# A change to a kernel

A Trainium2 kernel in Tile for eight cores. Each change is traced through the code before it is run; then its result is given, and at the end why.

## The inputs

From the reference program:

~~~python
D_MODEL = 1024
BATCH = 1
SEQ = 512
DEPTH = 1
DEC_BATCH = 1
DEC_SEQ = 1024
PAST_LEN = 128
D_MIX = D_MODEL
D_HYENA = D_MIX // 2
D_RET = D_MIX - D_HYENA
HYENA_ORDER = 2
N_RET_HEADS = 4
RET_HEAD_DIM = D_RET // N_RET_HEADS
RET_CHUNK = 128
D_FF = 2816
FILT_EMB = 33
FILT_BANDS = (FILT_EMB - 1) // 2
FILT_HIDDEN = 64
ROPE_BASE = 10000.0
NORM_EPS = 1e-6
HYENA_TARGET = 1e-2
FAST_DECAY_PCT = 0.3
SLOW_DECAY_PCT = 1.5
D_IN = (HYENA_ORDER + 1) * D_HYENA + 4 * D_RET
kernel_name = 'hybrid_hyena_retention_encoder'
~~~

The reference program's inputs, by name, type and shape, before any split over the cores:

~~~text
x_prompt: bfloat16 [1, 512, 1024]
x_sample: bfloat16 [1, 1024, 1024]
ffn1_pre_g: bfloat16 [1, 1024]
ffn1_w1: bfloat16 [1, 1024, 2816]
ffn1_w3: bfloat16 [1, 1024, 2816]
ffn1_w2: bfloat16 [1, 2816, 1024]
ffn1_post_g: bfloat16 [1, 1024]
mix_pre_g: bfloat16 [1, 1024]
w_in: bfloat16 [1, 1024, 3584]
short_w: bfloat16 [1, 3, 1536]
short_b: bfloat16 [1, 1536]
filt_w1: bfloat16 [1, 33, 64]
filt_b1: bfloat16 [1, 64]
filt_w2: bfloat16 [1, 64, 64]
filt_b2: bfloat16 [1, 64]
filt_w3: bfloat16 [1, 64, 64]
filt_b3: bfloat16 [1, 64]
filt_w4: bfloat16 [1, 64, 2048]
filt_freq: bfloat16 [1, 64]
hyena_bias: bfloat16 [1, 2, 512]
ret_log_decay_f: bfloat16 [1, 4]
ret_log_decay_b: bfloat16 [1, 4]
w_out: bfloat16 [1, 1024, 1024]
mix_post_g: bfloat16 [1, 1024]
ffn2_pre_g: bfloat16 [1, 1024]
ffn2_w1: bfloat16 [1, 1024, 2816]
ffn2_w3: bfloat16 [1, 1024, 2816]
ffn2_w2: bfloat16 [1, 2816, 1024]
ffn2_post_g: bfloat16 [1, 1024]
~~~

## The kernel

This version passes the check below. Parts that the changes do not touch are left out, as marked.

~~~python
import math
from contextlib import ExitStack
import ml_dtypes
import numpy as np
import concourse.bass as bass
import concourse.tile as tile
from concourse import mybir
from concourse.libnrt import ArmIdentity
from concourse.kernels.custom_comms.operand import get_peer_info
from concourse.kernels.custom_comms.mesh import (
    tile_mesh_allgather_device,
    tile_mesh_alltoall_device,
)
BF = mybir.dt.bfloat16
I32 = mybir.dt.int32
F32 = mybir.dt.float32
AF = mybir.ActivationFunctionType
OP = mybir.AluOpType
GROUPS = [list(range(8))]
EPS = 1e-6
D = 1024
FF = 2816
NFT = FF // 128
NT = 192
ALL8 = ("core_a", "core_b", "hbm")
MAGIC = 12582912.0
LNEXP = "natural_log_exp_and_others"
ACT = mybir.EngineType.Activation
def input_shard_spec():
    return {
        "x_prompt": (None, ALL8, None),
        "x_sample": (None, ALL8, None),
        "hyena_bias": (None, None, ALL8),
        "ret_log_decay_f": (None, ("core_a", "core_b")),
        "ret_log_decay_b": (None, ("core_a", "core_b")),
    }
def _bf(a):
    return np.ascontiguousarray(np.asarray(a, dtype=np.float32).astype(ml_dtypes.bfloat16))
def _f32(a):
    return np.ascontiguousarray(np.asarray(a, dtype=np.float32))
def _dft(L):
    H = L // 2
    n = np.arange(H) + 0.5
    m = {}
    for par, nm in ((0, "E"), (1, "O")):
# ... lines 46 to 50 left out
    T = H // 128
    def pack(ms):
        a = np.stack(ms)
        return a.reshape(4, T, 128, H).transpose(2, 0, 1, 3).reshape(128, 4 * T * H)
    return pack([m[o] for o in order]), pack([m[o].T for o in order])
def _tables():
# ... lines 57 to 71 left out
        be = (np.cos(phi) - np.sin(phi)).reshape(-1, 128)
# ... lines 73 to 78 left out
    for j in range(6):
        L = 1024 if j < 4 else 512
# ... lines 81 to 113 left out
def kernel(tc, ins, outs):
    nc = tc.nc
    pid = nc.partition_id()
    PE, V, S, G, SP = nc.tensor, nc.vector, nc.scalar, nc.gpsimd, nc.sync
# ... lines 118 to 120 left out
    with order, stack, nc.allow_non_contiguous_dma(reason="small vectors"):
        P = stack.enter_context(tc.sbuf_pool(name="persist", bufs=1))
        W = stack.enter_context(tc.sbuf_pool(name="wts", bufs=8))
        N = stack.enter_context(tc.sbuf_pool(name="norm", bufs=2))
# ... lines 125 to 127 left out
        def mmt(shape, dt=F32):
            return psM.tile(shape, dt, name="mm", tag="m")
        def flt(shape, dt=F32):
            return psS.tile(shape, dt, name="fl", tag="s")
        def acct(shape):
            return psA.tile(shape, F32, name="acc", tag="a")
        def sst(shape=(128, NT)):
            return psS.tile(list(shape), F32, name="ss", tag="s")
        def wt(shape):
            return W.tile(shape, BF, name="w", tag="w")
        xs = P.tile([128, D], BF, name="xs", tag="xs")
        xp = P.tile([64, D], BF, name="xp", tag="xp")
        mats = P.tile([128, 768], BF, name="mats")
        ident, anti, swp, ones, mean10, mean7 = (mats[:, i * 128 : (i + 1) * 128] for i in range(6))
        A = stack.enter_context(tc.sbuf_pool(name="act", bufs=4))
        class Ffn:
            def __init__(self, nm, wt):
                self.wt = wt
                self.w1 = ins[nm + "_w1"][0].rearrange("(k p) f -> p k f", p=128)
                self.w3 = ins[nm + "_w3"][0].rearrange("(k p) f -> p k f", p=128)
                self.w2 = ins[nm + "_w2"][0].rearrange("(f p) d -> p f d", p=128)
                self.xg = self.rs = None
                self.Y = [acct([128, 2, NT]) for _ in range(4)]
                self.pend = []
                self.w = {}
            def down(self):
                f, a, w2c, j = self.pend.pop(0)
                for dk in range(8):
                    PE.matmul(
                        self.Y[dk // 2][:, dk % 2, :],
                        w2c[:, j, dk * 128 : (dk + 1) * 128],
                        a[:],
                        start=(f == 0 and dk % 2 == 0),
                        stop=(f == NFT - 1),
                        skip_group_check=True,
                    )
            def load(self, c, part):
                if part == 0:
                    self.w[c] = [self.wt([128, 8, 256]), self.wt([128, 8, 256]), self.wt([128, 2, D])]
                if part < 2:
                    src = (self.w1, self.w3)[part][:, :, c * 256 : (c + 1) * 256]
                else:
                    src = self.w2[:, 2 * c : 2 * c + 2, :]
                SP.dma_start(out=self.w[c][part][:], in_=src)
            def chunk(self, c):
                if c not in self.w:
                    for part in range(3):
                        self.load(c, part)
                for j in range(2):
                    self.tile(c, j)
            def tile(self, c, j):
                w1c, w3c, w2c = self.w[c]
                ps = mmt([128, 2, NT])
                for i, w in enumerate((w1c, w3c)):
                    for k in range(8):
                        PE.matmul(ps[:, i, :], w[:, k, j * 128 : (j + 1) * 128], self.xg[:, k, :], start=(k == 0), stop=(k == 7))
                t1 = A.tile([128, NT], F32, name="t1", tag="t1")
                V.tensor_tensor(t1[:], ps[:, 0, :], self.rs[:], OP.mult)
                s = A.tile([128, NT], BF, name="s", tag="s")
                S.activation(s[:], t1[:], AF.Silu)
                a = A.tile([128, NT], BF, name="a", tag="a")
                V.tensor_tensor(a[:], ps[:, 1, :], s[:], OP.mult)
                self.pend.append((2 * c + j, a, w2c, j))
                if len(self.pend) > 2:
                    self.down()
            def finish(self):
                preload(self.pend[-1][1])
                for dk in range(8):
                    for f, a, w2c, j in self.pend:
                        PE.matmul(
                            self.Y[dk // 2][:, dk % 2, :],
                            w2c[:, j, dk * 128 : (dk + 1) * 128],
                            a[:],
                            start=False,
                            stop=(f == NFT - 1),
                            skip_group_check=True,
                        )
        gst0 = P.tile([8, 128], BF, name="gst0")
        gst = P.tile([40, 128], BF, name="gst")
        gst2 = P.tile([16, 128], BF, name="gst2")
        brow = P.tile([1, 192], BF, name="brow")
        ctab = P.tile([128, 486], F32, name="ctab")
        rot = ctab[:, 0:384].rearrange("p (a b) -> p a b", a=2)
        coef, misc, sel = ctab[:, 384:420], ctab[:, 420:422], ctab[:, 422:486]
        lgt = P.tile([128, 2], BF, name="lgt")
        hbr = P.tile([1, 2, 64], BF, name="hbr")
        wst = ExitStack()
        W1 = wst.enter_context(tc.sbuf_pool(name="wts1", bufs=13))
        Q = wst.enter_context(tc.sbuf_pool(name="filt", bufs=1))
        win = Q.tile([128, 12, 64], F32, name="win")
        zf = Q.tile([66, 2, 768], BF, name="zf", tag="gp")
        fw1 = Q.tile([66, 128], BF, name="fw1")
        fw2 = Q.tile([128, 128], BF, name="fw2")
        fw3 = Q.tile([128, 128], BF, name="fw3")
        fw4 = Q.tile([128, 2, 256], BF, name="fw4")
        def wt1(shape):
            return W1.tile(shape, BF, name="w1", tag="w1")
        names = ["ffn1_pre_g", "ffn1_post_g", "mix_pre_g", "mix_post_g", "ffn2_pre_g", "ffn2_post_g"]
        S.dma_start(out=mats[:, 0:128], in_=tab["mats"][:, 0:128])
        SP.dma_start(out=xs[:], in_=ins["x_sample"][0])
        SP.dma_start(out=xp[:], in_=ins["x_prompt"][0])
        S.dma_start(out=gst0[:], in_=ins[names[0]][0].rearrange("(a b) -> a b", b=128))
        S.dma_start(out=mats[:, 128:768], in_=tab["mats"][:, 128:768])
        for i, n in enumerate(names[1:]):
            G.dma_start(out=gst[8 * i : 8 * i + 8, :], in_=ins[n][0].rearrange("(a b) -> a b", b=128))
        epsb = P.tile([128, 1], F32, name="epsb")
        one1 = P.tile([128, 1], F32, name="one1")
        dum = P.tile([128, 1], F32, name="dum")
# ... lines 236 to 241 left out
        wz = P.tile([128, 512], BF, name="wz", tag="sq")
# ... lines 243 to 248 left out
        def later(out, in_):
            tiny.append((out, in_))
# ... lines 251 to 259 left out
        for t, n in ((fw2, "filt_w2"), (fw3, "filt_w3")):
            for h in range(2):
                later(t[h * 64 : h * 64 + 64, h * 64 : h * 64 + 64], ins[n][0])
        later(lgt[:, 0:1], ins["ret_log_decay_f"][0:1, 0:1].broadcast_to([128, 1]))
        later(lgt[:, 1:2], ins["ret_log_decay_b"][0:1, 0:1].broadcast_to([128, 1]))
        later(hbr[:], ins["hyena_bias"][:, :, :])
        for c in range(4):
# ... lines 267 to 274 left out
        G.dma_start(out=ctab[:], in_=tab["ctab"][bass.ds(pid, 1), :, :].rearrange("o p a -> (o p) a"))
        G.dma_start(out=win[:], in_=tab["win"][bass.ds(pid, 1), :, :].rearrange("o p (a b) -> (o p) a b", a=12))
# ... lines 277 to 283 left out
        xT = P.tile([128, 8, NT], F32, name="xT")
        idf = P.tile([128, 128], F32, name="idf")
        onef = P.tile([128, 128], F32, name="onef")
        G.memset(onef[:], 1.0)
        G.tensor_copy(idf[:], ident)
        gT = P.tile([128, 72], F32, name="gT")
# ... lines 290 to 292 left out
        def rstd_row(out, x, floor):
            l = N.tile([128, NT], F32, name="ln", tag="ln")
            S.activation(l[:], x, AF.Ln, bias=floor)
            S.activation(out, l[:], AF.Exp, scale=-0.5)
        def preload(like):
            with tc.manual_schedule(engines={ACT}):
                S.copy(dum[0 : like.shape[0], :], like[:, 0:1])
                S.preload_act_table_set(LNEXP)
        def tok_sums(ss, sq, k):
            PE.matmul(ss[:], mean10, sq[:, k, :], start=(k == 0), stop=(k == 7))
        def rms(ss, tagn):
            rs = P.tile([128, NT], F32, name="rs" + tagn)
            es = P.tile([128, NT], F32, name="es" + tagn)
            rstd_row(rs[:], ss, epsb[:])
            V.tensor_scalar(es[:], ss, EPS, EPS, OP.add, OP.mult)
            return rs, es
        def first_norm():
            xg = P.tile([128, 8, NT], BF, name="xg1", tag="xg")
            sq = P.tile([128, 8, NT], BF, name="sq1", tag="sq")
            ss = sst()
            for k in range(8):
                ps = psA.tile([128, NT], BF, name="tp", tag="a") if k % 2 else mmt([128, NT], BF)
                PE.transpose(ps[:, 0:128], xs[:, k * 128 : (k + 1) * 128], ident)
                PE.transpose(ps[:, 128:192], xp[:, k * 128 : (k + 1) * 128], ident[0:64, 0:64])
                V.tensor_scalar(xg[:, k, :], ps[:], gT[:, k : k + 1], None, OP.mult)
                S.activation(sq[:, k, :], ps[:], AF.Square)
                if k % 2 == 0:
                    V.tensor_copy(xT[:, k, :], ps[:])
                else:
                    S.copy(xT[:, k, :], ps[:])
                tok_sums(ss, sq, k)
            rs, es = rms(ss[:], "1")
            return xg, rs, es
        def prenorm(x, gcol, tagn):
            xg = P.tile([128, 8, NT], BF, name="xg" + tagn, tag="xg")
            sq = P.tile([128, 8, NT], BF, name="sq" + tagn, tag="sq")
            ss = sst()
            for k in range(8):
                S.activation(xg[:, k, :], x[:, k, :], AF.Copy, scale=gT[:, gcol + k : gcol + k + 1])
                if k in (0, 2, 4):
                    G.tensor_tensor(sq[:, k, :], x[:, k, :], x[:, k, :], OP.mult)
                else:
                    S.activation(sq[:, k, :], x[:, k, :], AF.Square)
                tok_sums(ss, sq, k)
            rs, es = rms(ss[:], tagn)
            return xg, rs, es
        def postnorm(Y, x, g, es, tagn):
            sq = P.tile([128, 8, NT], BF, name="sqp" + tagn, tag="sq")
            ss = sst()
            for b in range(4):
                o = sq[:, 2 * b : 2 * b + 2, :]
                S.activation(o, Y[b][:], AF.Square)
                for j in range(2):
                    k = 2 * b + j
                    tok_sums(ss, sq, k)
            sc = N.tile([128, NT], F32, name="sc", tag="sc")
            if es is not None:
                x2 = N.tile([128, NT], F32, name="x2", tag="x2")
                V.tensor_tensor(x2[:], ss[:], es, OP.add)
                rstd_row(sc[:], x2[:], 0.0)
            else:
                rstd_row(sc[:], ss[:], epsb[:])
            for k in range(8):
                t = N.tile([128, NT], F32, name="t", tag="t")
                V.scalar_tensor_tensor(t[:], Y[k // 2][:, k % 2, :], g[:, k : k + 1], sc[:], OP.mult, OP.mult)
                (V if k % 2 == 0 else G).tensor_tensor(x[:, k, :], x[:, k, :], t[:], OP.add)
        xg1, rs1, es1 = first_norm()
        ffn1.xg, ffn1.rs = xg1, rs1
        lg = P.tile([128, 2], F32, name="lg")
        g05 = P.tile([128, 16], F32, name="g05")
        frq = P.tile([128, 1], F32, name="frq")
        bfr = P.tile([128, 3], F32, name="bfr")
        dsc = P.tile([128, 9, 64], BF, name="dsc")
        TS = P.tile([128, 1920], BF, name="TS", tag="xs")
        TP = P.tile([64, 960], BF, name="TP", tag="xp")
        KT = P.tile([128, 2, 2, 12, 64], BF, name="KT")
        FW = P.tile([128, 10240], BF, name="FW")
        def fview(t, T):
            base, H = (0, 512) if T == 4 else (8192, 256)
            return t[:, base : base + 4 * T * H].rearrange("p (m t h) -> p m t h", m=4, t=T)
        sdg = [wt([128, 6, 256]) for _ in range(2)]
        def side():
# ... lines 375 to 389 left out
            for li, w in enumerate((fw1, fw2, fw3)):
                yield
                y = Q.tile([128, 768], F32, name="fy", tag="fy")
# ... lines 393 to 397 left out
                kk = Q.tile([128, 768], F32, name="fk", tag="fk")
# ... lines 399 to 401 left out
                hi = Q.tile([128, 768], BF, name="fhi", tag="fhi%d" % (li % 2))
                if li < 2:
                    S.activation(kk[:], y[:], AF.Sin, scale=two_pi)
                    lo = Q.tile([128, 768], BF, name="flo", tag="flo")
# ... lines 406 to 412 left out
            hw = Q.tile([128, 12, 4, 64], BF, name="hw", tag="hw")
            ab = Q.tile([128, 12, 256], BF, name="ab", tag="ab")
            for j in range(6):
# ... lines 416 to 419 left out
                for gr in range(2):
                    V.tensor_tensor(
                        hw[:, 2 * j + gr], ps[:, gr], win[:, 2 * j + gr, :].unsqueeze(1).broadcast_to([128, 4, 64]), OP.mult
                    )
                S.activation(ab[:, 2 * j : 2 * j + 2, :], hw[:, 2 * j : 2 * j + 2].rearrange("p a b c -> p a (b c)"), AF.Abs)
            for (j0, j1, sc) in ((0, 8, 1.0 / 4096), (8, 12, 1.0 / 2048)):
# ... lines 426 to 437 left out
                rn = Q.tile([128, 2], F32, name="rn", tag="rn")
                V.reciprocal(rn[:], ss[:])
                V.tensor_scalar(rn[:], rn[:], sc, None, OP.mult)
                dgr = Q.tile([128, 256], F32, name="dgr", tag="dgr")
# ... lines 442 to 445 left out
                rnw = Q.tile([128, 256], F32, name="rnw", tag="rnw")
                S.copy(rnw[:], rps[:])
                for jj in range(j0, j1, 2):
                    hj = hw[:, jj : jj + 2].rearrange("p a b c -> p a (b c)")
                    (G if jj % 4 else V).tensor_tensor(hj, hj, rnw[:].unsqueeze(1).broadcast_to([128, 2, 256]), OP.mult)
                row = hw[0:1, j0].rearrange("p (o d) c -> p o d c", d=2)
                V.scalar_tensor_tensor(row[:, :, 0, :], hbr[:], sc, row[:, :, 0, :], OP.mult, OP.add)
                V.memset(row[:, :, 1, :], 0.0)
            yield
            gp = Q.tile([128, 12, 2, 2, 64], BF, name="gp", tag="gp")
            hv = hw[:].rearrange("p j (o d) c -> p j o d c", d=2)
            V.tensor_tensor(gp[:, :, 0], hv[:, :, :, 0, :], hv[:, :, :, 1, :], OP.add)
            G.tensor_tensor(gp[:, :, 1], hv[:, :, :, 0, :], hv[:, :, :, 1, :], OP.subtract)
            gv = gp[:].rearrange("p (j g) a o c -> p j g (a o c)", g=2)
            sd = sdg
            V.tensor_tensor(sd[0][:], gv[:, :, 0, :], gv[:, :, 1, :], OP.add)
            G.tensor_tensor(sd[1][:], gv[:, :, 0, :], gv[:, :, 1, :], OP.subtract)
        steps = side()
        for c in range(11):
# ... lines 465 to 470 left out
            for j in range(2):
                ffn1.tile(c, j)
                if c >= 1:
                    next(steps, None)
        for _ in steps:
            pass
        ffn1.finish()
        postnorm(ffn1.Y, xT, g05[:, 0:8], es1[:], "1")
        xg2, rs2, es2 = prenorm(xT, 16, "2")
        for (T, j0, kt0) in ((4, 0, 0), (2, 4, 8)):
            fv = fview(FW, T)
            for eo in range(2):
                for kt in range(T):
# ... lines 484 to 494 left out
                    m = A.tile([128, 2, 192], F32, name="mk", tag="mk", bufs=2)
# ... lines 496 to 508 left out
        M = mst.enter_context(tc.sbuf_pool(name="mix", bufs=1, reuse_waits="tile"))
        IW = M.tile([128, 10240], BF, name="IW")
        win_ = ins["w_in"][0].rearrange("(k p) c -> p k c", p=128)
        sendH = M.tile([128, 8, 576], BF, name="sendH", tag="c1")
        recvH = M.tile([128, 8, 576], BF, name="recvH", tag="c2")
        rs2b = rs2[:].unsqueeze(1).broadcast_to([128, 2, NT])
        xst = ExitStack()
        WX = xst.enter_context(tc.sbuf_pool(name="wtsx", bufs=7, reuse_waits="tile"))
        def win_cols(c0):
            if 1536 <= c0 < 1536 + 7 * 256:
                w = WX.tile([128, 8, 256], BF, name="wx", tag="wx")
            else:
                w = wt([128, 8, 256])
            SP.dma_start(out=w[:], in_=win_[:, :, c0 : c0 + 256])
            return w
        def proj(w, j):
            ps = acct([128, NT])
            for k in range(8):
                PE.matmul(ps[:], w[:, k, j * 128 : (j + 1) * 128], xg2[:, k, :], start=(k == 0), stop=(k == 7))
            return ps
        hw_ = [win_cols(c * 256) for c in range(6)]
        for i in range(5):
            SP.dma_start(out=IW[:, i * 2048 : (i + 1) * 2048], in_=tab["dft_i"][:, i * 2048 : (i + 1) * 2048])
        rw = [win_cols(1536 + c * 256) for c in range(8)]
        for m in range(12):
            ps = proj(hw_[m // 2], m % 2)
            pr = m % 4
            V.tensor_tensor(
                sendH[:, 2 * pr : 2 * pr + 2, (m // 4) * NT : (m // 4 + 1) * NT],
                ps[:].unsqueeze(1).broadcast_to([128, 2, NT]),
                rs2b,
                OP.mult,
            )
        tile_mesh_alltoall_device(tc, recvH[:], sendH[:], replica_groups=GROUPS)
        nlb = A.tile([128, 1], F32, name="nlb", tag="nlb", bufs=1)
        V.tensor_scalar(nlb[:], lg[:, 1:2], -1.0, None, OP.mult)
        for (tl, np_, w, off, sh, col) in ((TS, 128, 960, 896, 64, 0), (TP, 64, 960, 448, 32, 1)):
            m = misc[0:np_, col : col + 1]
            bb = A.tile([128, 2], F32, name="bb", tag="bb%d" % col, bufs=1)
            V.tensor_scalar(bb[:, 0:1], lg[:, 0:1], misc[:, col : col + 1], None, OP.mult)
            V.tensor_scalar(bb[:, 1:2], nlb[:], misc[:, col : col + 1], None, OP.mult)
            a0, a1 = off - sh, off + np_
            for c0 in range(0, tl.shape[1], 960):
                io = W.tile([128, 1024], F32, name="io", tag="w")
                io = io[0:np_, 0:960]
                G.iota(io, [[1, 960]], base=c0 - off, channel_multiplier=-1, allow_small_or_imprecise_dtypes=True)
                e0, e1 = min(max(a0 - c0, 0), 960), min(max(a1 - c0, 0), 960)
                o = tl[:, c0 : c0 + 960]
                if e0 > 0:
                    S.activation(o[:, 0:e0], io[:, 0:e0], AF.Exp, scale=nlb[0:np_, :], bias=bb[0:np_, 1:2])
                if e1 < 960:
                    S.activation(o[:, e1:960], io[:, e1:960], AF.Exp, scale=lg[0:np_, 0:1], bias=bb[0:np_, 0:1])
                if e1 > e0:
                    d = A.tile([128, 2, 192], F32, name="dd", tag="mk", bufs=2)
                    d1, d2 = d[0:np_, 0, 0 : e1 - e0], d[0:np_, 1, 0 : e1 - e0]
                    V.tensor_scalar(d1, io[:, e0:e1], m, 0.0, OP.add, OP.max)
                    V.tensor_scalar(d2, io[:, e0:e1], m, 0.0, OP.add, OP.min)
                    V.tensor_scalar(d2, d2, nlb[0:np_, :], None, OP.mult)
                    V.scalar_tensor_tensor(d1, d1, lg[0:np_, 0:1], d2, OP.mult, OP.add)
                    S.activation(o[:, e0:e1], d1, AF.Exp)
        sendR = M.tile([128, 8, 640], BF, name="sendR", tag="c3")
        recvR = M.tile([128, 8, 640], BF, name="recvR")
        G.memset(sendR[64:128, :, 512:640], 0.0)
        rt = M.tile([128, 4, NT], F32, name="rt", tag="rt")
        V.tensor_tensor(rt[:, 0], rot[:, 0], rs2[:], OP.mult)
        V.tensor_tensor(rt[:, 1], rot[:, 1], rs2[:], OP.mult)
        for i in range(2):
            V.scalar_tensor_tensor(rt[:, 2 + i], rt[:, i], 128.0**-0.5, rs2[:], OP.mult, OP.mult)
        def rot_in(qk, h):
            ps = proj(rw[2 * qk + h // 2], h % 2)
            ab2 = A.tile([128, 2, NT], BF, name="rab", tag="rab", bufs=3)
            V.tensor_tensor(ab2[:], ps[:].unsqueeze(1).broadcast_to([128, 2, NT]), rt[:, 2 * qk : 2 * qk + 2], OP.mult)
            return ab2
        def rot_out(qk, h, ab2):
            ps2 = mmt([128, NT])
            PE.matmul(ps2[:], ident, ab2[:, 0], start=True, stop=False)
            PE.matmul(ps2[:], swp, ab2[:, 1], start=False, stop=True)
            if qk == 0:
                S.copy(sendR[:, 2 * h : 2 * h + 2, 0:64], ps2[:, 0:128].rearrange("p (a b) -> p a b", a=2))
                S.copy(sendR[:, 2 * h : 2 * h + 2, 64:96], ps2[:, 128:192].rearrange("p (a b) -> p a b", a=2))
            else:
                S.copy(sendR[:, 2 * h : 2 * h + 2, 192:384], ps2[:].unsqueeze(1).broadcast_to([128, 2, NT]))
        prev = None
        for qk in range(2):
            for h in range(4):
                cur = (qk, h, rot_in(qk, h))
                if prev:
                    rot_out(*prev)
                prev = cur
        rot_out(*prev)
        wv = rw[4:6]
        for (o, n, c0, np_) in ((0, 128, 384, 128), (128, 64, 512, 64)):
            ps = mmt([128, 512])
            for hh in range(2):
                for k in range(8):
                    PE.matmul(
                        ps[0:np_, hh * 256 : hh * 256 + 256], xg2[:, k, o : o + n], wv[hh][:, k, :], start=(k == 0), stop=(k == 7)
                    )
            for pr in range(2):
                S.copy(
                    sendR[0:np_].rearrange("p (h a) f -> p h a f", a=2)[:, :, pr, c0 : c0 + 128],
                    ps[0:np_, :].rearrange("p (h e) -> p h e", h=4),
                )
        for h in range(4):
            ps = proj(rw[6 + h // 2], h % 2)
            t1 = A.tile([128, NT], F32, name="t1", tag="t1")
            V.tensor_tensor(t1[:], ps[:], rs2[:], OP.mult)
            S.activation(sendR[:, 2 * h : 2 * h + 2, 96:160], t1[:, 0:128].rearrange("p (a b) -> p a b", a=2), AF.Silu)
            S.activation(sendR[:, 2 * h : 2 * h + 2, 160:192], t1[:, 128:192].rearrange("p (a b) -> p a b", a=2), AF.Silu)
        tile_mesh_alltoall_device(tc, recvR[:], sendR[:], replica_groups=GROUPS)
        wo = []
        wout = ins["w_out"][0].rearrange("(k p) d -> p k d", p=128)
        for i in range(4):
            w = wt([128, 2, D])
            SP.dma_start(out=w[:], in_=wout[:, 2 * i : 2 * i + 2, :])
            wo.append(w)
        xst.close()
        H = mst.enter_context(tc.sbuf_pool(name="hy", bufs=1, reuse_waits="tile"))
        uA = M.tile([128, 2, 3, 772], BF, name="uA", tag="c1")
# ... lines 628 to 638 left out
        Z = M.tile([128, 12, 192], BF, name="Z")
        sendY = M.tile([128, 8, NT], BF, name="sendY", tag="c3")
        recvY = M.tile([128, 8, NT], BF, name="recvY", tag="c2")
        sendO = M.tile([128, 8, 96], BF, name="sendO")
        recvO = M.tile([128, 8, 96], BF, name="recvO")
        def shortconv(T):
            u = uS if T == 4 else uP
            z0 = 0 if T == 4 else 8
            for ab_ in range(2):
                for i0 in range(0, T, 2):
                    ps = mmt([128, 2, 192])
                    for i in (i0, i0 + 1):
                        pv = ps[:, i - i0]
                        PE.matmul(pv, ones[0:1, :], brow[:], start=(i == i0), stop=False, skip_group_check=True)
                        for s in range(3):
                            b = i * 128 + (s if ab_ == 0 else 2 - s)
                            for i3 in range(3):
                                PE.matmul(
                                    pv[:, i3 * 64 : i3 * 64 + 64],
                                    u[:, ab_, i3, b : b + 128],
                                    dsc[:, 3 * i3 + s, :],
                                    start=False,
                                    stop=(s == 2),
                                    skip_group_check=True,
                                )
                    z = z0 + ab_ * T + i0
                    S.copy(Z[:, z : z + 2, :], ps[:])
                    yield
        def fold(T, a, b):
            sd = H.tile([128, 2, T, 64], BF, name="sd", tag="sdz%d" % T)
            V.tensor_tensor(sd[:, 0], a, b, OP.add)
            V.tensor_tensor(sd[:, 1], a, b, OP.subtract)
            return sd
        def hyena(T, sd):
            z0, kt0 = (0, 0) if T == 4 else (8, 8)
            fv, iv = fview(FW, T), fview(IW, T)
            psum = acct if T == 4 else flt
            for o in range(2):
                pk = []
                both = flt([128, 2, 2 * T, 64]) if T == 2 else None
                for pm in range(2):
                    ps = both[:, pm] if T == 2 else acct([128, 2 * T, 64])[:]
                    for eo in range(2):
                        for kt in range(T):
                            for nt in range(T):
                                PE.matmul(
                                    ps[:, eo * T + kt, :],
                                    fv[:, 2 * pm + eo, nt, kt * 128 : (kt + 1) * 128],
                                    sd[:, (eo + pm) % 2, nt, :],
                                    start=(nt == 0),
                                    stop=(nt == T - 1),
                                )
                    if T == 4:
                        b = H.tile([128, 2 * T, 64], BF, name="pm", tag="pm%d" % pm)
                        S.copy(b[:], ps)
                        pk.append(b[:])
                        yield
                if T == 2:
                    b = H.tile([128, 2, 2 * T, 64], BF, name="pmb", tag="pmb")
                    S.copy(b[:], both[:])
                    pk = [b[:, 0], b[:, 1]]
                    yield
                kr, ki = KT[:, 0, o, kt0 : kt0 + 2 * T, :], KT[:, 1, o, kt0 : kt0 + 2 * T, :]
                t = H.tile([128, 4, 2 * T, 64], BF, name="tk", tag="tk%d" % T, bufs=1)
                y = H.tile([128, 2, 2 * T, 64], BF, name="yk", tag="yk%d" % T, bufs=1)
# ... lines 704 to 728 left out
                e = H.tile([128, T, 64], BF, name="ev", tag="ev%d" % T)
                S.copy(e[:], ps[:, 0])
                yield
                yy = H.tile([128, 2, T, 64], BF, name="yy", tag="yy%d" % T)
                V.tensor_tensor(yy[:, 0], ps[:, 1], e[:], OP.add)
                V.scalar_tensor_tensor(yy[:, 1], ps[:, 1], -1.0, e[:], OP.mult, OP.add)
                yv = yy[:].rearrange("p a t c -> p (a t) c")
                gate = Z[:, z0 : z0 + 2 * T, 64 * (o + 1) : 64 * (o + 2)]
                if o == 0:
                    zz = H.tile([128, 2 * T, 64], BF, name="zz", tag="zz%d" % T)
                    V.tensor_tensor(zz[:], yv, gate, OP.mult)
                    sd = fold(T, zz[:, 0:T], zz[:, T : 2 * T])
                else:
                    zz = H.tile([128, 2 * T, 2, 64], BF, name="zd", tag="zd%d" % T, bufs=1)
                    for u in range(2):
                        V.tensor_tensor(zz[:, :, u, :], yv, gate, OP.mult)
                yield
            if T == 2:
                both = flt([128, 2, 2, 128])
            for ab_ in range(2):
                ps = acct([128, 4, 128])[:] if T == 4 else both[:, ab_]
                for i in range(T):
                    PE.matmul(
# ... lines 752 to 757 left out
                if T == 4:
                    S.copy(sendY[:, 4 * ab_ : 4 * ab_ + 4, 0:128], ps)
            if T == 2:
                S.copy(sendY[:, :, 128:192], both[:].rearrange("p a i (r t) -> p (a i r) t", r=2))
            yield
        class Ret:
            def __init__(self, T):
                big = T == 4
                self.n, self.kv = (64, 128) if big else (32, 64)
                self.q0, self.k0, self.v0 = (0, 192, 384) if big else (64, 320, 512)
                self.g0, self.c0 = (96, 0) if big else (160, 64)
                self.tab = TS if big else TP
                self.big = big
                self.sc, self.sm = {}, {}
                self.o = None
            def score(self, r):
                n, kv = self.n, self.kv
                ps = flt([kv, 8, n]) if not self.big and r % 2 else mmt([kv, 8, n])
                PE.matmul(ps[:], recvR[:, r, self.k0 : self.k0 + kv], recvR[:, :, self.q0 : self.q0 + n], start=True, stop=True)
                self.sc[r] = ps
            def mask(self, r):
                n, kv = self.n, self.kv
                sm = H.tile([kv, 8, n], BF, name="sm", tag="sm%d" % n, bufs=3)
                c0 = (7 - r) * kv
                m = self.tab[:, c0 : c0 + 8 * kv].rearrange("p (a b) -> p a b", b=kv)[:, :, 0:n]
                src = self.sc.pop(r)
                eng = V
                if r % 2:
                    eng = G
                    b = H.tile([kv, 8, n], BF, name="sb", tag="sb%d" % n, bufs=2)
                    S.copy(b[:], src[:])
                    src = b
                eng.tensor_tensor(sm[:], src[:], m, OP.mult)
                self.sm[r] = sm
            def out(self, r):
                if self.o is None:
                    self.o = mmt([128, 8 * self.n])
                PE.matmul(
                    self.o[:],
                    recvR[0 : self.kv, r, self.v0 : self.v0 + 128],
                    self.sm.pop(r)[:].rearrange("p a b -> p (a b)"),
                    start=(r == 0),
                    stop=(r == 7),
                )
            def square(self):
                n = self.n
                self.sq = H.tile([128, 8 * n], BF, name="rsq", tag="rsq%d" % n)
                S.activation(self.sq[:], self.o[:], AF.Square)
            def norm(self):
                n = self.n
                ss = flt([128, 8 * n])
                PE.matmul(ss[:], mean7, self.sq[:], start=True, stop=True)
                self.sd = rsd[:, 0:512] if self.big else rsd[:, 512:768]
                S.activation(self.sd, ss[:], AF.Ln, bias=epsb[:])
                S.activation(self.sd, self.sd, AF.Exp, scale=-0.5)
            def gate(self):
                n = self.n
                og = H.tile([128, 8 * n], BF, name="rog", tag="rog%d" % n)
                V.tensor_tensor(og[:], self.o[:], self.sd, OP.mult)
                V.tensor_tensor(
                    sendO[:, :, self.c0 : self.c0 + n],
                    og[:].rearrange("p (a b) -> p a b", a=8),
                    recvR[:, :, self.g0 : self.g0 + n],
                    OP.mult,
                )
        rsd = M.tile([128, 768], F32, name="rsd", tag="rt")
        yR = M.tile([128, 4, NT], BF, name="yR")
        yT = M.tile([128, 4, NT], BF, name="yT")
        with tc.manual_schedule(engines={mybir.EngineType.PE, mybir.EngineType.DVE, ACT}):
            first = lambda T, z: fold(T, Z[:, z : z + T, 0:64], Z[:, z + T : z + 2 * T, 0:64])
            for _ in shortconv(4):
                pass
            sc2 = shortconv(2)
            next(sc2)
            h4 = hyena(4, first(4, 0))
            preload(sendR[:, 0, 96:192])
            next(h4)
            next(h4)
            next(sc2)
            rS, rP = Ret(4), Ret(2)
            rS.score(0)
            rS.score(1)
            next(h4)
            next(h4)
            h2 = hyena(2, first(2, 8))
            do = {"4": lambda: next(h4), "2": lambda: next(h2)}
            plan = "m0 m1 4 2 o0 s2 o1 s3 m3 4 2 m2 4 4 2 o2 s4 o3 s5 m5 4 4 2 m4 4 2 o4 s6 o5 s7 m7 4 2 m6 4 2 o6 o7 2 2"
            for w in plan.split():
                if w in do:
                    do[w]()
                else:
                    {"s": rS.score, "m": rS.mask, "o": rS.out}[w[0]](int(w[1]))
            tile_mesh_alltoall_device(tc, recvY[:], sendY[:], replica_groups=GROUPS)
            rP.score(0)
            rP.score(1)
            rS.square()
            rP.mask(0)
            rP.mask(1)
            rP.score(2)
            rP.score(3)
            rP.mask(2)
            rP.mask(3)
            rS.norm()
            for r in range(0, 8, 2):
                rP.out(r)
                rP.out(r + 1)
                if r < 4:
                    for q in (r + 4, r + 5):
                        rP.score(q)
                        rP.mask(q)
                if r == 2:
                    rS.gate()
            rP.square()
            rP.norm()
            V.tensor_copy(yT[0:64], recvY[0:64].rearrange("p (k a) f -> p k a f", a=2)[:, :, 0, :])
            V.tensor_copy(yT[64:128], recvY[64:128].rearrange("p (k a) f -> p k a f", a=2)[:, :, 1, :])
            rP.gate()
            tile_mesh_alltoall_device(tc, recvO[:], sendO[:], replica_groups=GROUPS)
            ry = recvO[:].rearrange("p (h a) f -> p h a f", a=2)
            for (o, n, c0) in ((0, 64, 0), (64, 32, 128)):
                V.tensor_copy(yR[:, :, c0 : c0 + 2 * n].rearrange("p h (a b) -> p h a b", a=2), ry[:, :, :, o : o + n])
            Y2 = [acct([128, 2, NT]) for _ in range(4)]
            for k, dk in [(k, dk) for k in range(4) for dk in range(8)] + [(k, dk) for dk in range(8) for k in range(4, 8)]:
                PE.matmul(
                    Y2[dk // 2][:, dk % 2, :],
                    wo[k // 2][:, k % 2, dk * 128 : (dk + 1) * 128],
                    yT[:, k, :] if k < 4 else yR[:, k - 4, :],
                    start=(k == 0 and dk % 2 == 0),
                    stop=(k == 7),
                    skip_group_check=True,
                )
        mst.close()
        F = stack.enter_context(tc.sbuf_pool(name="fin", bufs=1, reuse_waits="tile"))
        postnorm(Y2, xT, gT[:, 24:32], None, "m")
        xg3, rs3, es3 = prenorm(xT, 32, "3")
        ffn2 = Ffn("ffn2", wt)
        ffn2.xg, ffn2.rs = xg3, rs3
        xts = F.tile([128, D], F32, name="xts")
        xtp = F.tile([64, D], F32, name="xtp")
        est = F.tile([128, 2], F32, name="est")
# ... lines 898 to 902 left out
        for c in range(11):
            ffn2.chunk(c)
            if c < 2:
# ... lines 906 to 910 left out
                for k in range(4):
                    PE.transpose(ps[:, k * 128 : (k + 1) * 128], xT[:, 4 * c + k, 128:192], idf[:])
                S.copy(xtp[:, c * 512 : (c + 1) * 512], ps[:])
        ffn2.finish()
        home = {(a.node_id_4, a.logical): a.pa for a in (ArmIdentity(k, n=512) for k in range(512))}
        sF = F.tile([128, D], BF, name="sF")
        pF = F.tile([64, D], BF, name="pF")
        oS = F.tile([128, 8, D], BF, name="oS")
        oP = F.tile([64, 8, D], BF, name="oP")
# ... lines 920 to 923 left out
        gY = P.tile([128, 8, NT], BF, name="gY", tag="xg")
        sqf = P.tile([128, 8, NT], BF, name="sqf", tag="sq")
# ... lines 926 to 935 left out
        scf = F.tile([128, 2], F32, name="scf")
        for i, n in ((0, 128), (1, 64)):
            V.tensor_tensor(scf[0:n, i : i + 1], ssf[0:n, i : i + 1], est[0:n, i : i + 1], OP.add)
            S.activation(scf[0:n, i : i + 1], scf[0:n, i : i + 1], AF.Ln)
            S.activation(scf[0:n, i : i + 1], scf[0:n, i : i + 1], AF.Exp, scale=-0.5)
        with tc.collective(replica_groups=GROUPS, shared_outs=[oS[:], oP[:]], sems=3) as cc:
            pieces = []
            for h in range(2):
# ... lines 944 to 954 left out
            for arm in tc.SwitchCoreId([mybir.EngineType.Pool], n=512):
                r = arm.logical % 8
                me = (arm.node_id_4, arm.logical)
                to = get_peer_info(arm.pa, home[(arm.node_id_4, arm.logical - r)])
                for i, (o, src, c0, c1) in enumerate(pieces):
                    cc.remote_dma(
                        o[:, r, c0:c1], src[:, c0:c1], remote_sem=cc.sems[i],
                        pid=to.peer_pid, routing_id=to.peer_routing_id, dma_engine_mask=to.peer_dma_mask,
                    )
                if r == 0:
                    inc = 0
                    for q in range(8):
                        src_pa = home[(arm.node_id_4, arm.logical + q)]
                        inc += get_peer_info(src_pa, arm.pa).peer_dma_mask.bit_count()
                    for i, (o, src, c0, c1) in enumerate(pieces):
                        cc.wait_inc(cc.sems[i], inc, acquire=[o[:, :, c0:c1]])
        ov = outs[1][0].rearrange("(r p) d -> p r d", p=128)
        for h in range(2):
# ... lines 973 to 975 left out
~~~

## The check

Each version is built for the chip and then run in the instruction-level simulator with its race detector on. The run must end, and the outputs must be finite and agree with the reference within bounds. A version can fail by a data race, a semaphore race, a deadlock, NaN or inf, wrong values, a read of memory that it has not written, or a refusal by the build. The simulator fills memory that was never written with NaN and refuses most reads of bytes that still belong to an earlier tile. Tile gives a tile its slot at its first write; tiles of one tag take their slots in the order in which the code first writes them, while other ready work may be reordered; a deadlock over slots is found when the kernel is built.

## Change 1, to the kernel above

~~~diff
--- before.py
+++ after.py
@@ -513,9 +513,9 @@
         recvH = M.tile([128, 8, 576], BF, name="recvH", tag="c2")
         rs2b = rs2[:].unsqueeze(1).broadcast_to([128, 2, NT])
         xst = ExitStack()
-        WX = xst.enter_context(tc.sbuf_pool(name="wtsx", bufs=7, reuse_waits="tile"))
+        WX = xst.enter_context(tc.sbuf_pool(name="wtsx", bufs=6, reuse_waits="tile"))
         def win_cols(c0):
-            if 1536 <= c0 < 1536 + 7 * 256:
+            if 1536 <= c0 < 1536 + 6 * 256:
                 w = WX.tile([128, 8, 256], BF, name="wx", tag="wx")
             else:
                 w = wt([128, 8, 256])
@@ -566,9 +566,9 @@
                     V.tensor_scalar(d2, d2, nlb[0:np_, :], None, OP.mult)
                     V.scalar_tensor_tensor(d1, d1, lg[0:np_, 0:1], d2, OP.mult, OP.add)
                     S.activation(o[:, e0:e1], d1, AF.Exp)
-        sendR = M.tile([128, 8, 640], BF, name="sendR", tag="c3")
-        recvR = M.tile([128, 8, 640], BF, name="recvR")
-        G.memset(sendR[64:128, :, 512:640], 0.0)
+        sendR = M.tile([128, 8, 544], BF, name="sendR", tag="c3")
+        recvR = M.tile([128, 8, 544], BF, name="recvR")
+        G.memset(sendR[64:128, :, 416:544], 0.0)
         rt = M.tile([128, 4, NT], F32, name="rt", tag="rt")
         V.tensor_tensor(rt[:, 0], rot[:, 0], rs2[:], OP.mult)
         V.tensor_tensor(rt[:, 1], rot[:, 1], rs2[:], OP.mult)
@@ -587,7 +587,7 @@
                 S.copy(sendR[:, 2 * h : 2 * h + 2, 0:64], ps2[:, 0:128].rearrange("p (a b) -> p a b", a=2))
                 S.copy(sendR[:, 2 * h : 2 * h + 2, 64:96], ps2[:, 128:192].rearrange("p (a b) -> p a b", a=2))
             else:
-                S.copy(sendR[:, 2 * h : 2 * h + 2, 192:384], ps2[:].unsqueeze(1).broadcast_to([128, 2, NT]))
+                S.copy(sendR[:, 2 * h : 2 * h + 2, 96:288], ps2[:].unsqueeze(1).broadcast_to([128, 2, NT]))
         prev = None
         for qk in range(2):
             for h in range(4):
@@ -597,7 +597,7 @@
                 prev = cur
         rot_out(*prev)
         wv = rw[4:6]
-        for (o, n, c0, np_) in ((0, 128, 384, 128), (128, 64, 512, 64)):
+        for (o, n, c0, np_) in ((0, 128, 288, 128), (128, 64, 416, 64)):
             ps = mmt([128, 512])
             for hh in range(2):
                 for k in range(8):
@@ -609,12 +609,6 @@
                     sendR[0:np_].rearrange("p (h a) f -> p h a f", a=2)[:, :, pr, c0 : c0 + 128],
                     ps[0:np_, :].rearrange("p (h e) -> p h e", h=4),
                 )
-        for h in range(4):
-            ps = proj(rw[6 + h // 2], h % 2)
-            t1 = A.tile([128, NT], F32, name="t1", tag="t1")
-            V.tensor_tensor(t1[:], ps[:], rs2[:], OP.mult)
-            S.activation(sendR[:, 2 * h : 2 * h + 2, 96:160], t1[:, 0:128].rearrange("p (a b) -> p a b", a=2), AF.Silu)
-            S.activation(sendR[:, 2 * h : 2 * h + 2, 160:192], t1[:, 128:192].rearrange("p (a b) -> p a b", a=2), AF.Silu)
         tile_mesh_alltoall_device(tc, recvR[:], sendR[:], replica_groups=GROUPS)
         wo = []
         wout = ins["w_out"][0].rearrange("(k p) d -> p k d", p=128)
@@ -764,8 +758,8 @@
             def __init__(self, T):
                 big = T == 4
                 self.n, self.kv = (64, 128) if big else (32, 64)
-                self.q0, self.k0, self.v0 = (0, 192, 384) if big else (64, 320, 512)
-                self.g0, self.c0 = (96, 0) if big else (160, 64)
+                self.q0, self.k0, self.v0 = (0, 96, 288) if big else (64, 224, 416)
+                self.c0 = 0 if big else 64
                 self.tab = TS if big else TP
                 self.big = big
                 self.sc, self.sm = {}, {}
@@ -812,72 +806,47 @@
                 S.activation(self.sd, self.sd, AF.Exp, scale=-0.5)
             def gate(self):
                 n = self.n
-                og = H.tile([128, 8 * n], BF, name="rog", tag="rog%d" % n)
-                V.tensor_tensor(og[:], self.o[:], self.sd, OP.mult)
                 V.tensor_tensor(
                     sendO[:, :, self.c0 : self.c0 + n],
-                    og[:].rearrange("p (a b) -> p a b", a=8),
-                    recvR[:, :, self.g0 : self.g0 + n],
+                    self.o[:].rearrange("p (a b) -> p a b", a=8),
+                    self.sd.rearrange("p (a b) -> p a b", a=8),
                     OP.mult,
                 )
+        sil = H.tile([128, 4, NT], BF, name="sil")
+        def out_gate(h):
+            ps = proj(rw[6 + h // 2], h % 2)
+            t1 = A.tile([128, NT], F32, name="t1", tag="t1")
+            V.tensor_tensor(t1[:], ps[:], rs2[:], OP.mult)
+            S.activation(sil[:, h, :], t1[:], AF.Silu)
         rsd = M.tile([128, 768], F32, name="rsd", tag="rt")
         yR = M.tile([128, 4, NT], BF, name="yR")
         yT = M.tile([128, 4, NT], BF, name="yT")
         with tc.manual_schedule(engines={mybir.EngineType.PE, mybir.EngineType.DVE, ACT}):
             first = lambda T, z: fold(T, Z[:, z : z + T, 0:64], Z[:, z + T : z + 2 * T, 0:64])
+            S.copy(dum[0:64, :], sendR[0:64, 7, 416:417])
+            S.preload_act_table(AF.Silu)
             for _ in shortconv(4):
                 pass
             sc2 = shortconv(2)
             next(sc2)
             h4 = hyena(4, first(4, 0))
-            preload(sendR[:, 0, 96:192])
-            next(h4)
-            next(h4)
-            next(sc2)
             rS, rP = Ret(4), Ret(2)
-            rS.score(0)
-            rS.score(1)
-            next(h4)
-            next(h4)
-            h2 = hyena(2, first(2, 8))
-            do = {"4": lambda: next(h4), "2": lambda: next(h2)}
-            plan = "m0 m1 4 2 o0 s2 o1 s3 m3 4 2 m2 4 4 2 o2 s4 o3 s5 m5 4 4 2 m4 4 2 o4 s6 o5 s7 m7 4 2 m6 4 2 o6 o7 2 2"
-            for w in plan.split():
-                if w in do:
-                    do[w]()
-                else:
-                    {"s": rS.score, "m": rS.mask, "o": rS.out}[w[0]](int(w[1]))
-            tile_mesh_alltoall_device(tc, recvY[:], sendY[:], replica_groups=GROUPS)
-            rP.score(0)
-            rP.score(1)
-            rS.square()
-            rP.mask(0)
-            rP.mask(1)
-            rP.score(2)
-            rP.score(3)
-            rP.mask(2)
-            rP.mask(3)
-            rS.norm()
-            for r in range(0, 8, 2):
-                rP.out(r)
-                rP.out(r + 1)
-                if r < 4:
-                    for q in (r + 4, r + 5):
-                        rP.score(q)
-                        rP.mask(q)
-                if r == 2:
-                    rS.gate()
-            rP.square()
-            rP.norm()
-            V.tensor_copy(yT[0:64], recvY[0:64].rearrange("p (k a) f -> p k a f", a=2)[:, :, 0, :])
-            V.tensor_copy(yT[64:128], recvY[64:128].rearrange("p (k a) f -> p k a f", a=2)[:, :, 1, :])
-            rP.gate()
-            tile_mesh_alltoall_device(tc, recvO[:], sendO[:], replica_groups=GROUPS)
-            ry = recvO[:].rearrange("p (h a) f -> p h a f", a=2)
-            for (o, n, c0) in ((0, 64, 0), (64, 32, 128)):
-                V.tensor_copy(yR[:, :, c0 : c0 + 2 * n].rearrange("p h (a b) -> p h a b", a=2), ry[:, :, :, o : o + n])
-            Y2 = [acct([128, 2, NT]) for _ in range(4)]
-            for k, dk in [(k, dk) for k in range(4) for dk in range(8)] + [(k, dk) for dk in range(8) for k in range(4, 8)]:
+            ch = {4: h4}
+            def start2():
+                ch[2] = hyena(2, first(2, 8))
+            def put_gate(h):
+                out_gate(h)
+                if h == 3:
+                    preload(sil[:, 3, :])
+            def send():
+                tile_mesh_alltoall_device(tc, recvY[:], sendY[:], replica_groups=GROUPS)
+            def take():
+                for a in range(2):
+                    V.tensor_copy(yT[64 * a : 64 * a + 64], recvY[64 * a : 64 * a + 64].rearrange("p (k a) f -> p k a f", a=2)[:, :, a, :])
+            Y2 = []
+            def w_out(k, dk):
+                if not Y2:
+                    Y2.extend(acct([128, 2, NT]) for _ in range(4))
                 PE.matmul(
                     Y2[dk // 2][:, dk % 2, :],
                     wo[k // 2][:, k % 2, dk * 128 : (dk + 1) * 128],
@@ -886,6 +855,31 @@
                     stop=(k == 7),
                     skip_group_check=True,
                 )
+            do = {
+                "4": lambda: next(h4), "2": lambda: next(ch[2]), "c2": lambda: next(sc2), "f2": start2,
+                "send": send, "take": take,
+                "sq": rS.square, "nm": rS.norm, "gt": rS.gate, "SQ": rP.square, "NM": rP.norm, "GT": rP.gate,
+            }
+            on = {
+                "s": rS.score, "m": rS.mask, "o": rS.out, "S": rP.score, "M": rP.mask, "O": rP.out,
+                "g": put_gate, "w": lambda k: [w_out(k, dk) for dk in range(8)],
+            }
+            plan = (
+                "4 4 g0 c2 4 4 f2 4 2 g1 s0 s1 m1 4 2 m0 4 2 4 4 2 4 g2 2 4 2 2 g3 s2 s3 o0 o1 m3 4 4 2 m2 2 send "
+                "s4 s5 m5 m4 o2 o3 s6 s7 m7 m6 o4 o5 S0 S1 M1 M0 o6 o7 sq S2 S3 M3 M2 O0 O1 nm S4 S5 M5 M4 "
+                "take w0 O2 O3 S6 S7 M7 M6 gt w1 O4 O5 w2 O6 O7 SQ w3 NM GT"
+            )
+            for w in plan.split():
+                do[w]() if w in do else on[w[0]](int(w[1]))
+            tile_mesh_alltoall_device(tc, recvO[:], sendO[:], replica_groups=GROUPS)
+            ry = recvO[:].rearrange("p (h a) f -> p h a f", a=2)
+            for (o, n, c0) in ((0, 64, 0), (64, 32, 128)):
+                yv = yR[:, :, c0 : c0 + 2 * n].rearrange("p h (a b) -> p h a b", a=2)
+                gv = sil[:, :, c0 : c0 + 2 * n].rearrange("p h (a b) -> p h a b", a=2)
+                V.tensor_tensor(yv, ry[:, :, :, o : o + n], gv, OP.mult)
+            for dk in range(8):
+                for k in range(4, 8):
+                    w_out(k, dk)
         mst.close()
         F = stack.enter_context(tc.sbuf_pool(name="fin", bufs=1, reuse_waits="tile"))
         postnorm(Y2, xT, gT[:, 24:32], None, "m")
~~~

### Trace

1. The diff, hunk by hunk.
   - `WX` goes from 7 to 6 buffers, so `rw[6]` and `rw[7]` both come from `W` (tag "w", 8 buffers).
   - `sendR` and `recvR` shrink from 640 to 544 columns: q 0..96, k 96..288, v 288..416 and 416..544. The memset moves to 416:544.
   - The gate projection before the all-to-all is removed.
   - `Ret` gets new offsets, and `gate` becomes a single product `self.o * self.sd`.
   - `sil` (pool `H`, 1536 bytes) and `out_gate` are new. They use PSUM tag "a", `t1` and a Silu.
   - The manual block is replaced by a plan string. It interleaves `g` (gate), `s/m/o` (rS), `S/M/O` (rP), `take`, `send` and `w` (output projection). It touches PSUM tags "a", "m", "s" and SBUF tags `sm64`, `sm32` (3 buffers each) and `sb64`, `sb32` (2 each).
   - `sil` is applied when `yR` is formed.

2. Weight slots. `win_cols` sends c0 = 1536..2816 (c = 0..5) to `WX`, which is six tiles for six buffers. `W` receives six `hw_`, `rw[6]`, `rw[7]`, three `io` and four `wo`. The `io` tiles reuse `hw_` slots once the `proj` matmuls that read them have finished. The seven tiles after `rw[7]` can find six slots plus one released `io`; at worst `wo[3]` waits for `rw[6]`, whose last reader is g1. PE does not need `wo[3]` before the last `for dk` loop (k = 6, 7). `xst.close()` comes before `out_gate`, but `rw[6:8]` live in `W`, so they survive it. Closed.

3. Column offsets. rS: q0 = 0 (64), k0 = 96 (128), v0 = 288 (128). rP: q0 = 64 (32), k0 = 224 (64), v0 = 416 (128). The writers are `0:64`, `64:96`, `96:288` (k as 192 columns, so 96..224 and 224..288), and c0 = 288 and 416. All 544 columns are written, with partitions 64..127 of 416..544 by the memset. Consistent.

4. Space. Removed: `rog64` 1024 and `rog32` 512 bytes. Added: `sil` 4·192·2 = 1536 bytes. `sendR`, `recvR` and `WX` shrink. No growth.

5. Operands of the new `gate`. One input is PSUM (`self.o`), the other is fp32 SBUF (`rsd`), and the output is bf16 SBUF. The Trainium skill's PSUM page allows a Vector instruction one tensor input from PSUM, so this is legal. `sil[:, h, :]` is written by Silu for h = 0..3 at g0..g3, before the `yv` products read it. `sendR[0:64, 7, 416:417]` is written by the v copy. What `S.preload_act_table` accepts is not printed.

6. Generator counts. The old block advanced `h4` 4 + 9 = 13 times and `h2` 9 times. The new plan up to `send` has "4" thirteen times (4 4, 4 4, 4, 4, 4, 4 4, 4, 4, 4 4) and "2" nine times. `sc2` is advanced twice, and `f2` follows `c2`. Thus `sendY` is complete at `send`. Lines 704 to 728 and 752 to 757 are left out, but the equal counts settle this.

7. PSUM tag "m". The pool's buffer count is left out. The old plan held `o`, s2 and s3 together, likely with PE work between s3 and m2 that Vector needed, so at least three buffers exist. The new plan's rS part holds `o`, s4, s5, then `o`, s6, s7. In rP, when O0 first writes its accumulator, rS.o and S2 are live, which makes three. Sufficient on its own.

8. Tag `sm64`, 3 buffers. m1 and m0 take two, and o0 and o1 release them. m3 and m2 take two, and m5 takes the third. m4 (Vector) is a fourth while sm3, sm2 and sm5 live, so m4 must wait for o2 or o3. Can PE reach o2? After m4 the plan has "o2 o3". PE's items before o2 are s4 and s5, which need only "m" slots freed by m2 and m3. PE reaches o2, sm2 is released, and m4 proceeds. m6 works the same way behind o4, since only s6 and s7 lie between. Closed by the plan text `s4 s5 m5 m4 o2 o3 s6 s7 m7 m6 o4 o5`.

9. Tag `sm32`, first trips. M1 and M0 take two slots, M3 the third. M2 (Vector) waits for O0 or O1. PE's items before O0 are S2 and S3. O0 needs sm0, already written, and a third "m" slot, which S0 gave up at M0. M2 proceeds after O0.

10. Tag `sm32`, middle trip: `S4 S5 M5 M4 take w0 O2 O3`. After O0 and O1 the live tiles are sm3 and sm2. M5's product (GpSimd) is written first in code order and takes the third slot. M4 runs on Vector (`eng = V` for even r) and needs a fourth slot. Only O2, O3 or O5 can release one, and all are PE matmuls: `self.sm.pop(r)` in `out`.

11. What stands before O2 on PE? The plan puts `w0` there: eight matmuls with rhs `yT[:, 0, :]`. `yT` is written only in `take`, by two `V.tensor_copy`. `take` comes after M4 in the plan. The block is `manual_schedule` over PE, DVE and ACT, so Vector issues M4 before `take`, and PE issues `w0` before O2.

12. The cycle: M4 (Vector) waits for a `sm32` slot from O2 or O3 (PE); O2 stands behind w0 (PE); w0 waits for `take` (Vector); `take` stands behind M4. Could M4 get the third slot and leave M5 waiting on GpSimd, which is not in the manual set? Tiles of one tag are first written in code order, and M5's tile comes first. Could another slot exist? `tag="sm%d" % n, bufs=3` gives rP exactly three, separate from rS's. The old code had four masks before `out(0)`, but only `rS.norm` lay between, whose matmul needs ACT's work and no mask's product, and the `yT` copies came after all rP outputs. Nothing breaks the cycle.

13. Remaining places. At `S6 S7 M7 M6 gt w1 O4 O5`, sm5 and sm4 are live, so M7 takes the third slot and M6 waits for O4 behind w1, which needs only the `yT` already written. That alone would run. The final `yv` products read `recvO` and all of `sil`, both written.

14. Weighing. Offsets, space, operands and generator counts close. The `sm32` cycle holds on every schedule that keeps the written order of PE and Vector and the first-write order of the tag, and slot deadlocks are found when the kernel is built. The forecast is a deadlock over the `sm32` slots at M4 against w0. The remaining doubt is whether manual scheduling keeps each engine's written order, as its name and use here indicate.

Verdict before the run: it deadlocks (chance of passing: 8 in 100).

### Result

The version deadlocked.

~~~text
concourse.bass_interp.DeadlockException: Deadlock detected!
Tile w_2840 (needed by I-2843, InstDMACopy from kernel.py::171) is waiting for a slot of tag 'w' (without tag= or offset=, a tile's tag is its name) of pool 'wts' (bufs=8); all of that tag's slots are held by w_1823, w_1825, w_1827, w_1829, w_2775, w_2776, w_2777, w_2839.
Tile sm_2578 (needed by I-2579, InstTensorTensor from kernel.py::784) is waiting for a slot of tag 'sm32' of pool 'hy' (bufs=3); all of that tag's slots are held by sm_2557, sm_2561, sm_2574.
If the tiles on a line above must be live at the same time, raise bufs= for their tag or give some of them another tag.
Core 0, ins I-2580, InstTensorCopy from kernel.py::845 deadlocked waiting for instruction I-2579, InstTensorTensor from kernel.py::784 to start in instruction I-2580
Core 0, ins I-2581, InstTensorCopy from kernel.py::845 deadlocked waiting for instruction I-2580, InstTensorCopy from kernel.py::845 to start in instruction I-2581
Core 0, ins I-2586, InstMatmult from kernel.py::850 deadlocked waiting for instruction I-2580, InstTensorCopy from kernel.py::845 to complete in instruction I-2586
Core 0, ins I-2586, InstMatmult from kernel.py::850 deadlocked waiting for instruction I-2581, InstTensorCopy from kernel.py::845 to complete in instruction I-2586
Core 0, ins I-2587, InstMatmult from kernel.py::850 deadlocked waiting for instruction I-2586, InstMatmult from kernel.py::850 to start in instruction I-2587
Core 0, ins I-2588, InstMatmult from kernel.py::850 deadlocked waiting for ins
~~~

## Trying a fix

Steps 10 to 12 found it: `sm_2578` is M4's tile, the `sm32` holders are M3's, M2's and M5's. I-2580 and I-2581 are `take`, I-2586 begins `w0`. The `w_2840` line is likely the consequence: `ffn2.load` waiting behind unused `wo` tiles. The message is cut.

~~~diff
--- before.py
+++ after.py
@@ -868,5 +868,5 @@
                 "4 4 g0 c2 4 4 f2 4 2 g1 s0 s1 m1 4 2 m0 4 2 4 4 2 4 g2 2 4 2 2 g3 s2 s3 o0 o1 m3 4 4 2 m2 2 send "
                 "s4 s5 m5 m4 o2 o3 s6 s7 m7 m6 o4 o5 S0 S1 M1 M0 o6 o7 sq S2 S3 M3 M2 O0 O1 nm S4 S5 M5 M4 "
-                "take w0 O2 O3 S6 S7 M7 M6 gt w1 O4 O5 w2 O6 O7 SQ w3 NM GT"
+                "take O2 O3 w0 S6 S7 M7 M6 gt w1 O4 O5 w2 O6 O7 SQ w3 NM GT"
             )
             for w in plan.split():
~~~

O2 and O3 now precede `w0` on PE and need only tiles of M2 and M3, which O0 and O1 let through. Their release admits M4, then `take`, then `w0`. M6 still waits for O4, but `w1` needs only the finished `yT`. No buffer or byte is added, and the "m" peak stays three. What remains is a fault beyond the old stopping point, such as the final product or left-out lines. Chance of passing: 88 in 100.

The patched version passed the check.

The run confirms that O2 and O3 ahead of `w0` end the deadlock and that nothing behind it fails the check; the patched version was not run on a chip. It cures the fault. `w0` no longer runs ahead of O2 and O3, and M4 still waits for a slot. `take` ahead of M4 would also break the cycle, untested. "which O0 and O1 let through" is false of M3, whose tile took the free third slot; M2's alone waited.

## Why change 1 failed

The rule that decides: tiles of one tag get their slots at first write, in code order, as the check states, and the message shows PE and Vector keeping their written order in the `manual_schedule` block. A mask on Vector (even r) that waits for a slot therefore holds all later Vector work. Before the change the `yT` copies and the output projection came after every rP output, so no releasing matmul stood behind them.

On a chip. The build stops while the instructions are being ordered, so no program exists and nothing reaches a chip.

The trace in hindsight. The forecast was right. Steps 10 to 12 decided it, and they hold. Recounted: thirteen advances of `h4` and nine of `h2` in both versions (before the change, four of the thirteen are plain `next(h4)` calls outside the plan string), three `io` tiles, 1536 bytes for both `sil` and the removed `rog` pair.

Step 7's "PE work between s3 and m2 that Vector needed" is wrong: the "4" and "2" there do only Vector work. Its "at least three buffers exist" follows from the patched pass: `rS.o` and S2 hold two slots of "m", and O0 needs a third before M2 can get its `sm32` slot and release S2's. The result settles step 14's doubt on written order. The patched version settles step 5's `S.preload_act_table` for the build and the simulator. Step 2 did not foresee the `w` line, which is likely a consequence. Step 13's wait of M6 for O4 behind `w1` stays in the patched version, and its pass bears out that this wait ends.

To carry over. When a plan string moves work between manually ordered engines, count the live tiles of each tag at each token, and for every one over `bufs=` (here M2 is over it too, and harmless) check that nothing queued before the releasing instruction on its own engine needs, directly or through another engine, the waiting instruction or one ordered behind it.
